# A change to a kernel

A Trainium2 kernel in Tile. Each change is traced through the code before it is run; then its result is given, and at the end why.

## The inputs

From the reference program:

~~~python
D_MODEL = 2048
BATCH = 1
SEQ = 256
DEPTH = 1
POOL_WIDTH = D_MODEL // 4
POOL_WINDOWS = (2, 4, 8, 16)
N_POOL_GROUPS = len(POOL_WINDOWS)
POOL_GROUP = POOL_WIDTH // N_POOL_GROUPS
RWKV_WIDTH = D_MODEL - POOL_WIDTH
HEAD_SIZE = 64
N_RWKV_HEADS = RWKV_WIDTH // HEAD_SIZE
DECAY_LORA = 64
AAA_LORA = 64
GATE_LORA = 224
RWKV_IN = 3 * RWKV_WIDTH + DECAY_LORA + AAA_LORA + GATE_LORA
IN_WIDTH = POOL_WIDTH + RWKV_IN
D_FF = 5632
MACARON_WEIGHT = 0.5
N_SUBLAYERS = 3
N_MOD = 3
NORM_EPS = 1e-6
LN_X_EPS = 1e-5 * HEAD_SIZE
kernel_name = 'hybrid_pool_rwkv7_macaron_block'
_drawn_inputs = setup_inputs
def setup_inputs(seed: int = 0) -> dict:
    key = jax.random.key(seed)
    ks = jax.random.split(key, 32)
    f32 = jnp.float32
    L, D = DEPTH, D_MODEL
    def nrm(k, shape, scale):
        return jax.random.normal(k, shape, f32) * scale
    return {
        'x': nrm(ks[0], (BATCH, SEQ, D), 1.0),
        'c': nrm(ks[1], (BATCH, D), 1.0),
        'w_ada': nrm(ks[2], (L, D, N_SUBLAYERS * N_MOD * D), 0.1 * D ** -0.5),
        'b_ada': nrm(ks[3], (L, N_SUBLAYERS * N_MOD * D), 0.02),
        'norm_pre': 1.0 + nrm(ks[4], (L, N_SUBLAYERS, D), 0.05),
        'norm_post': 1.0 + nrm(ks[5], (L, N_SUBLAYERS, D), 0.05),
        'ffn1_w_gate': nrm(ks[6], (L, D, D_FF), D ** -0.5),
        'ffn1_w_up': nrm(ks[7], (L, D, D_FF), D ** -0.5),
        'ffn1_w_down': nrm(ks[8], (L, D_FF, D), D_FF ** -0.5),
        'w_in': nrm(ks[9], (L, D, IN_WIDTH), D ** -0.5),
        'mu_shift': jax.random.uniform(ks[10], (L, RWKV_IN), f32, 0.0, 1.0),
        'pool_w': nrm(ks[11], (L, N_POOL_GROUPS, POOL_GROUP, POOL_GROUP), POOL_GROUP ** -0.5),
        'pool_scale': 1.0 + nrm(ks[12], (L, POOL_WIDTH), 0.1),
        'w0': jax.random.uniform(ks[13], (L, RWKV_WIDTH), f32, -6.0, 1.0),
        'w2': nrm(ks[14], (L, DECAY_LORA, RWKV_WIDTH), 0.1 * DECAY_LORA ** -0.5),
        'a0': nrm(ks[15], (L, RWKV_WIDTH), 0.1),
        'a2': nrm(ks[16], (L, AAA_LORA, RWKV_WIDTH), 0.5 * AAA_LORA ** -0.5),
        'g2': nrm(ks[17], (L, GATE_LORA, RWKV_WIDTH), GATE_LORA ** -0.5),
        'k_k': 0.85 + nrm(ks[18], (L, RWKV_WIDTH), 0.05),
        'k_a': 1.0 + nrm(ks[19], (L, RWKV_WIDTH), 0.05),
        'r_k': nrm(ks[20], (L, N_RWKV_HEADS, HEAD_SIZE), 0.1),
        'lnx_w': 1.0 + nrm(ks[21], (L, RWKV_WIDTH), 0.05),
        'lnx_b': nrm(ks[22], (L, RWKV_WIDTH), 0.02),
        'w_out': nrm(ks[23], (L, D, D), D ** -0.5),
        'ffn2_w_gate': nrm(ks[24], (L, D, D_FF), D ** -0.5),
        'ffn2_w_up': nrm(ks[25], (L, D, D_FF), D ** -0.5),
        'ffn2_w_down': nrm(ks[26], (L, D_FF, D), D_FF ** -0.5),
    }
def setup_inputs(seed=0):
    import zlib
    import numpy as np
    out = dict(_drawn_inputs(seed))
    spreads = {}
    factors = {'w2': 8.0, 'k_k': 2.977, 'lnx_b': 5.743}
    for name, (base, spread) in spreads.items():
        noise = np.random.default_rng([zlib.crc32(name.encode()), seed]).standard_normal(out[name].shape)
        drawn = base * np.exp(spread * noise) if base else spread * noise
        out[name] = jnp.asarray(drawn.astype(out[name].dtype))
    for name, factor in factors.items():
        out[name] = (out[name] * factor).astype(out[name].dtype)
    return out
~~~

## The kernel

This version passes the check below. Parts that the changes do not touch are left out, as marked.

~~~python
# ... lines 1 to 4 stand in the diff
import concourse.tile as tile
from concourse import mybir
from concourse.bass_utils import run_bass_kernel_spmd
F32 = mybir.dt.float32
F32R = mybir.dt.float32r
AF = mybir.ActivationFunctionType
ALU = mybir.AluOpType
PSUM = bass.MemoryType.PSUM
P = 128
T = 256
D = 2048
KD = D // P
# ... lines 17 to 30 left out
POOL_WINDOWS = (2, 4, 8, 16)
R = 1536
NP = R // P
RWKV_IN = 3 * R + 64 + 64 + 224
# ... lines 35 to 40 stand in the diff
                ("lmask", 2 * H), ("hmask", 2), ("eye", C), ("recip", 4 * 16),
                ("same", P), ("bmask", C // B), ("b32mask", H // B), ("imask", B))
def constant_pack():
    p, f = np.arange(P)[:, None], np.arange(P)[None, :]
    q, j = p % C, np.arange(C)[None, :]
    same = (p // C == f // C).astype(np.float32)
    levels = []
    o, i = p % H, np.arange(H)[None, :]
    for s in (8, 16):
        levels.append((o == i) | ((o // (2 * s) == i // (2 * s)) & (o % (2 * s) >= s) & (i % (2 * s) < s)))
    recip = np.concatenate([1.0 / np.minimum(np.arange(1, 17), w) for w in POOL_WINDOWS])
    parts = {
        "ident": p == f,
        "quads": p % 32 == np.arange(32)[None, :],
        "blocks": same,
        "center": (q == j) - 1.0 / C,
        "tri": same * (p <= f) * LOG_DECAY,
        "gmask": np.concatenate([q < j, q <= j], 1),
        "lmask": np.concatenate(levels, 1),
        "hmask": q // H == np.arange(2)[None, :],
        "eye": q == j,
        "recip": np.broadcast_to(recip, (P, 64)),
        "same": p // B == f // B,
        "bmask": q // B == np.arange(C // B)[None, :],
        "b32mask": p % H // B == np.arange(H // B)[None, :],
        "imask": q % B == np.arange(B)[None, :],
    }
    return np.ascontiguousarray(np.concatenate([parts[k].astype(np.float32) for k, _ in CONST_LAYOUT], 1))
class Block:
    def __init__(self, ctx, tc, I, out):
        self.ctx, self.tc, self.nc, self.I, self.out = ctx, tc, tc.nc, I, out
        pool = lambda name, bufs, **kw: ctx.enter_context(tc.tile_pool(name=name, bufs=bufs, **kw))
# ... lines 73 to 75 left out
        self.small = pool("small", 2)
        self.dram = pool("dram", 2, space=bass.MemoryType.DRAM)
        self.sxx, self.rpre, self.rpost, self.xbias, self.ybias, self.xz, self.rzz, self.up = ({} for _ in range(8))
# ... lines 79 to 84 left out
    def tile(self, pool, shape, dt=F32, tag=None, **kw):
        return pool.tile(shape, dt, tag=tag, name=self.name(tag), **kw)
# ... lines 87 to 92 left out
        at = 0
# ... lines 94 to 102 left out
    def load_columns(self, groups, psum):
# ... lines 104 to 118 left out
        for items, used in sets:
            st = self.work()[:, 0, :P]
# ... lines 121 to 139 left out
    def column(self, key, i):
        for off, take, ct, at in self.col[key]:
            if off <= i < off + take:
                return ct[:, at + i - off:at + i - off + 1]
        raise KeyError((key, i))
    def columns(self, key, i0, n):
        for off, take, ct, at in self.col[key]:
# ... lines 147 to 150 left out
        raw = self.tile(self.raws, [P, nkt, nc_], tag=tag, **({"bufs": bufs} if bufs else {}))
# ... lines 152 to 154 left out
    def split(self, raw, into=None):
        nc = self.nc
        shape = list(raw.shape)
# ... lines 158 to 175 left out
        ps = self.tile(psum, [P, 512], tag="mm")
# ... lines 177 to 198 left out
        per = 512 // width
# ... lines 200 to 202 left out
        for kk in range(k0, k0 + 4, per):
# ... lines 204 to 227 left out
                sums = self.tile(self.small, [P, 2 * n, 4], tag="sums")
# ... lines 229 to 254 left out
    def ln_exp(self, *args, **kw):
        a = self.nc.scalar.activation(*args, **kw)
        self.after(a, self.table, "activation table")
        return a
# ... lines 259 to 263 left out
        self.ln_exp(out, out, AF.Exp, scale=-0.5)
# ... lines 265 to 268 left out
        return self.tile(self.small, [P, 1], tag="row", bufs=32)
# ... lines 270 to 285 left out
    def pre_rows(self, tt, k0, n):
        cs = slice(k0 * P, (k0 + n) * P)
# ... lines 288 to 323 left out
    def post_begin(self, s, weight, more, psum, rows, junk):
# ... lines 325 to 331 left out
        ps = self.tile(psum, [P, 512], tag="mm")
        nc.tensor.transpose(ps[:KD, :P], g, self.ident)
        flat = self.tile(self.small, [KD, P], tag="grow", bufs=1)
# ... lines 335 to 337 left out
        for h, row in enumerate(rows):
            nc.scalar.dma_start(row, dram[h * 1024:(h + 1) * 1024].partition_broadcast(P))
        self.post_g, self.junk, self.more = rows, junk, more
        self.stats = self.tile(self.small, [P, 2, 3, 5], tag="stats")
        self.base, self.chain = {}, ([], [])
    def post_rows(self, cb, tt, c0, n, y, total=None):
        nc = self.nc
        cs = slice(cb * 512 + c0, cb * 512 + c0 + n)
# ... lines 346 to 349 left out
        st = lambda i: self.stats[:, tt, i, piece:piece + 1]
# ... lines 351 to 428 left out
    def row_bias(self, s, scale, bias):
        out, half = self.row(), self.row()
# ... lines 431 to 438 left out
        self.up[tt] = self.row()
# ... lines 440 to 444 left out
    def post_update(self, tt, k0, n):
        cs = slice(k0 * P, (k0 + n) * P)
        x = self.x[:, tt, cs]
        return self.nc.vector.scalar_tensor_tensor(x, self.y[:, tt, cs], self.rpost[tt], x, ALU.mult, ALU.add)
    def rows_mm(self, ps, tt, hi, lo, x, start, stop):
        nc = self.nc
        ts = slice(tt * P, (tt + 1) * P)
# ... lines 452 to 454 left out
    def rows_block(self, load, nkt, per, x, banks, apart, done, more=(), warm=None, wide=1):
# ... lines 456 to 458 left out
        def use(b, k0, hi, lo):
            tt, c0, n = parts[b]
            cs = slice(c0 % 512, c0 % 512 + n)
            for k in range(per):
                kt = k0 + k
# ... lines 464 to 488 left out
    def outer(self, blocks, loads, block, tick, piece):
        nc = self.nc
        for q, (b0, bn) in enumerate(blocks):
            block(b0, bn)
            for i, (w, c0, n, outs, parts) in enumerate(loads):
# ... lines 494 to 502 left out
                row, t0, t1 = outs, 0, KD - 1
                if parts is not None:
                    banks = [outs() for _ in parts]
                    row = [((2 * b + j) * P, bank[:, j, :], j == 0, j == 1) for b, bank in enumerate(banks)
                           for j in range(2)]
                    t0, t1 = k0, k0 + kn - 1
                for pc in range(0, kn, nk):
                    hi, lo = self.split(raw[:, pc:pc + nk, :])
                    for off, ps, first, last in row:
                        for k in range(nk):
                            kt = k0 + pc + k
                            cs = slice(off, off + P)
# ... lines 515 to 522 left out
    def ffn(self, wg, wu, wd, every, mm, actp, blocks, block, outer_tick, first, spill, spare, groups, post_begin, post_done, ahead):
# ... lines 524 to 527 left out
        bank = lambda: self.tile(mm, [P, 2, T], tag="mm")
        pair = lambda dt: self.tile(actp, [P, 2, 2, T], dt, tag="act")
        def tick(more=True):
# ... lines 531 to 534 left out
        def act(gate, up, spare=False):
# ... lines 536 to 569 left out
        for i, (gate, up) in enumerate(zip(*pss)):
# ... lines 571 to 574 left out
        for gi, n in enumerate(groups):
            for f in range(f0 if gi else first + spill, f0 + n, 2):
                pss = []
                for w in (wg, wu):
                    ps = [bank() for _ in range(2)]
                    pss.append(ps)
                    for kc in range(2):
                        raw = self.load(w, 8 * kc, 8, f * P, 2 * P)
                        tick()
                        for pc in range(2):
                            hi, lo = self.split(raw[:, 4 * pc:4 * pc + 4, :])
                            for c in range(2):
                                for k in range(4):
                                    kt = 8 * kc + 4 * pc + k
                                    cs = slice(c * P, (c + 1) * P)
# ... lines 590 to 593 left out
            if final:
                self.use_ln_exp([last])
                rows = [self.tile(actp, [P, 1024], tag="act") for _ in range(2)]
                junk = self.tile(actp, [P, 2, 512], tag="act")
                total = self.tile(actp, [P, 1024], tag="act")
                post_begin(rows, [junk[:, i, :] for i in range(2)])
            for cb in range(4):
                apart = final and cb == 3
                banks = [self.tile(mm, [P, 512], tag="mm") for _ in range(3 if apart else 2)]
# ... lines 603 to 606 left out
                def done(tt, c0, n, ps):
# ... lines 608 to 610 left out
                    elif final:
                        t = total[:, tt * 512 + c0:tt * 512 + c0 + n]
                        self.post_rows(cb, tt, c0, n, t, lambda: nc.vector.tensor_tensor(t, y, ps, ALU.add))
                    else:
                        nc.vector.tensor_tensor(y, y, ps, ALU.add)
                    if apart and c0 + n == 512:
                        post_done(tt)
                self.rows_block(load, n, 2, lambda k: acts[k], banks, apart, done, warm=mm if ahead else None)
            f0 += n
            acts = []
    def load_x(self, tt):
        self.nc.sync.dma_start(self.x[:, tt, :], self.I["x"][tt * P:(tt + 1) * P, :])
    def store(self, tt):
        for q in range(4):
            self.post_update(tt, 4 * q, 4)
            cs = slice(q * 512, (q + 1) * 512)
            self.nc.sync.dma_start(self.out[tt * P:(tt + 1) * P, cs], self.x[:, tt, cs])
    def shift(self, out, ps, key, i):
        nc = self.nc
        nc.scalar.activation(out, ps, AF.Copy, scale=self.column("1-" + key, i))
        nc.vector.scalar_tensor_tensor(out[:, 1:], ps[:, :T - 1], self.column(key, i), out[:, 1:],
                                       ALU.mult, ALU.add)
    def dense(self, w, c0, n, x, cb):
        ps = self.tile(self.mm, [P, 2, T], tag="mm")
        for kc in range(2):
            raw = self.load(w, 8 * kc, 8, c0, n * P)
            self.tick()
            for pc in range(4):
                hi, lo = self.split(raw[:, 2 * pc:2 * pc + 2, :])
                for c in range(n):
                    for k in range(2):
                        kt = 8 * kc + 2 * pc + k
                        cs = slice(c * P, (c + 1) * P)
                        self.mm3(ps[:, c, :], hi[:, k, cs], lo[:, k, cs], x[:, kt], kt == 0 and c == 0,
                                 kt == KD - 1 and c == n - 1)
# ... lines 646 to 651 left out
    def mixer(self, ctx):
        nc, tc, I = self.nc, self.tc, self.I
        pool = lambda name, bufs, **kw: ctx.enter_context(tc.tile_pool(name=name, bufs=bufs, **kw))
        self.chunks, self.every = 0, ADA_MIXER
        self.mm = pool("mmx", 2, space=PSUM)
        self.pa = pool("pa", 1, space=PSUM)
# ... lines 658 to 665 stand in the diff
        xa = self.tile(self.w1, [P, T], tag="xa")
# ... lines 667 to 695 stand in the diff
        banks = [bank(t) for t in ("sa", "ga", "pb", "zb", "sb")]
        loads = [(w_in, lora0, 352, [(0, banks[0][:, 0, :], True, False), (P, banks[0][:, 1, :], False, True),
                                     (352 - P, banks[1][:, 0, :], True, True)], None)]
        for which in range(3):
            loads.append((w_in, POOL_WIDTH + which * R, 2 * P,
                          [(i * P, banks[2 + which][:, i, :], i == 0, i == 1) for i in range(2)], None))
        self.outer(BLOCKS, loads, lambda k0, n: self.next_block(1, k0, n, self.mm), lambda q, i: self.tick() if q >= 3 else None, 512)
        for i in range(3):
            lora(i, banks[i // 2][:, i % 2, :])
        self.use_ln_exp(last)
        self.xw, self.xa, self.xg = xw, xa, xg
        for i in range(2):
            for which in range(3):
                take(which, i, banks[2 + which][:, i, :])
        for g in range(NP // 2):
            lw = self.load_lora(g)
            if g:
                for which in range(3):
# ... lines 714 to 726 stand in the diff
            y = self.yT[:, k, :]
            nc.scalar.copy(self.hT[:, k, 0, :], y)
            nc.vector.tensor_tensor(self.hT[:, k, 1, :], y, self.hT[:, k, 0, :].bitcast(F32), ALU.subtract)
# ... lines 730 to 736 stand in the diff
            banks = [row(t) for t in tags]
            if q == 3:
                self.ada_finish(((7, 6), ADA_AHEAD), self.mm)
            w = 2 if q == 0 else 1
            def load(kc):
                raw = self.load(I["w_out"], 4 // w * kc, 4 // w, q * 512, w * 512)
                self.tick()
# ... lines 744 to 757 stand in the diff
        nc.scalar.copy(u[:, PAD:], ps)
        cur, step = u, 1
        while step < win:
            nxt = s[0] if cur is not s[0] else s[1]
            nc.vector.tensor_tensor(nxt[:, PAD:], cur[:, PAD:], cur[:, PAD - step:PAD + T - step], ALU.add)
            cur, step = nxt, 2 * step
        pooled = s[0] if cur is not s[0] else s[1]
        head, rest = slice(PAD, PAD + 16), slice(PAD + 16, PAD + T)
        nc.vector.scalar_tensor_tensor(pooled[:, rest], cur[:, rest], 1.0 / win, u[:, rest], ALU.mult, ALU.subtract)
        nc.vector.tensor_tensor(pooled[:, head], cur[:, head], self.recip[:, i * 16:(i + 1) * 16], ALU.mult)
        nc.vector.tensor_tensor(pooled[:, head], pooled[:, head], u[:, head], ALU.subtract)
        po = self.tile(self.pa, [P, 512], tag="sa")[:, :T]
        nc.tensor.matmul(po, pw, pooled[:, PAD:], start=True, stop=True)
        nc.scalar.activation(self.yT[:, i, :], po, AF.Copy, scale=self.column("pool_scale", i))
# ... lines 772 to 779 stand in the diff
        nc.sync.dma_start(a2[C:, :], I["a2"][:, cs])
        nc.sync.dma_start(g2[:, 0, :], I["g2"][:P, cs])
# ... lines 782 to 1010 stand in the diff
        self.x = self.tile(self.big, [P, 2, D], tag="x")
        self.y = self.tile(self.big, [P, 2, D], tag="y")
        self.yT = self.y.rearrange("p t (k c) -> p (t k) c", c=T)
        self.hT = self.tile(self.big, [P, KD, 2, T], F32R, tag="hT")
        self.col = {}
        vec = lambda *names: [(n, I[n]) for n in names]
# ... lines 1017 to 1022 left out
        for i in range(5):
# ... lines 1024 to 1026 left out
            if i == 1:
                self.load_columns(vec("norm_pre", "norm_post", "pool_scale", "k_k"), mm)
                self.load_columns([("b_ada", I["b_ada"][:P * P])], mm)
            if i < 4:
                self.ada_step(mm)
        for tt in range(2):
            self.pre_begin(tt)
    def begin_rest(self, mm):
        nc, I = self.nc, self.I
        nc.sync.dma_start(self.consts[:, P + 32:], I["consts"][:, P + 32:])
        self.load_columns([("b_ada_tail", I["b_ada"][P * P:])] + [(n, I[n]) for n in ("a0", "k_a", "r_k", "lnx_w", "lnx_b")]
                          + [("mu_shift", I["mu_shift"][:38 * P]), ("mu_tail", I["mu_shift"][RWKV_IN - P:])], mm)
        self.col["b_ada"] += [(P + off, take, ct, at) for off, take, ct, at in self.col["b_ada_tail"]]
    def phase(self, ctx, raws, split, ada_bufs, split_ahead=0):
# ... lines 1041 to 1043 left out
        self.raws = ctx.enter_context(tc.tile_pool(name=self.name("raws"), bufs=raws))
        if split:
            self.split_pool = ctx.enter_context(tc.tile_pool(name=self.name("split"), bufs=split))
    def ffn_pools(self, ctx):
        tc = self.tc
        self.phase(ctx, 4, 4, 4)
        work = ctx.enter_context(tc.tile_pool(name=self.name("work"), bufs=2))
        self.work = lambda: self.tile(work, [P, 4, T], tag="work")
        self.work_as = lambda dt: self.tile(work, [P, 2, 2, T], dt, tag="work")
        mm = ctx.enter_context(tc.tile_pool(name=self.name("mm"), bufs=8, space=PSUM))
        return mm, ctx.enter_context(tc.tile_pool(name=self.name("act"), bufs=8))
    def run(self):
        I = self.I
        self.constants()
        with ExitStack() as ph:
            mm, actp = self.ffn_pools(ph)
            self.begin(mm)
            def block(k0, n):
                q = [b[0] for b in FIRST_BLOCKS].index(k0)
                self.ada_finish(((1, 0), q), mm)
                for tt in range(2):
                    self.pre_rows(tt, k0, n)
                self.pre_block(0, k0, n, mm)
# ... lines 1067 to 1072 left out
            self.ffn(I["ffn1_w_gate"], I["ffn1_w_up"], I["ffn1_w_down"], ADA_FFN1, mm, actp, FIRST_BLOCKS, block, tick,
# ... lines 1074 to 1078 left out
        with ExitStack() as ph:
            mm, actp = self.ffn_pools(ph)
            def block(k0, n):
                self.ada_finish(((7, 6), [b[0] for b in FIRST_BLOCKS].index(k0)), mm)
                self.next_block(2, k0, n, mm)
# ... lines 1084 to 1086 left out
            self.ffn(I["ffn2_w_gate"], I["ffn2_w_up"], I["ffn2_w_down"], ADA_FFN2, mm, actp, FIRST_BLOCKS,
                     block, tick, FF_OUTER, FF_SPILL, (FF_SPILL + FF_OUTER) // 2 - 8, GROUPS,
                     lambda *a: (self.ada_finish((8,), mm), self.post_begin(2, 0.5, False, mm, *a)),
                     self.store, False)
NAMES = ("x", "c", "w_ada", "b_ada", "norm_pre", "norm_post", "ffn1_w_gate", "ffn1_w_up", "ffn1_w_down",
         "w_in", "mu_shift", "pool_w", "pool_scale", "w0", "w2", "a0", "a2", "g2", "k_k", "k_a", "r_k",
         "lnx_w", "lnx_b", "w_out", "ffn2_w_gate", "ffn2_w_up", "ffn2_w_down")
FLAT = {"c", "b_ada", "norm_pre", "norm_post", "mu_shift", "pool_scale", "w0", "a0", "k_k", "k_a", "r_k",
        "lnx_w", "lnx_b"}
def host_layout(inputs):
    arrays = {}
    for n in NAMES:
        a = np.asarray(inputs[n])[0]
        arrays[n] = np.ascontiguousarray(a.reshape(-1) if n in FLAT else a)
    arrays["consts"] = constant_pack()
# ... lines 1102 to 1108 stand in the diff
        Block(ctx, tc, I, out).run()
    r = run_bass_kernel_spmd(nc, [{f"in_{n}_dram": a for n, a in arrays.items()}], core_ids=[0])
    return np.asarray(r.results[0]["out_0_dram"]).reshape(1, T, D)
~~~

## The check

Each version is built for the chip and then run in the instruction-level simulator with its race detector on. The run must end, and the outputs must be finite and agree with the reference within bounds. A version can fail by a data race, a semaphore race, a deadlock, NaN or inf, wrong values, a read of memory that it has not written, or a refusal by the build. The simulator fills memory that was never written with NaN and refuses most reads of bytes that still belong to an earlier tile. Tile gives a tile its slot at its first write; tiles of one tag take their slots in the order in which the code first writes them, while other ready work may be reordered; a deadlock over slots is found when the kernel is built.

## Change 1, to the kernel above

~~~diff
--- before.py
+++ after.py
@@ -1,4 +1,5 @@
 from contextlib import ExitStack, nullcontext
+from itertools import cycle
 import numpy as np
 import concourse.bacc as bacc
 import concourse.bass as bass
@@ -35,6 +36,7 @@
 C = 64
 H = C // 2
 NC = T // C
+U = 2 * NC
 B = 8
 LOG_DECAY = -float(np.exp(-0.5))
 CONST_LAYOUT = (("ident", P), ("quads", 32), ("blocks", P), ("center", C), ("tri", P), ("gmask", P),
@@ -658,8 +660,12 @@
         self.w1 = pool("w1", 1)
         self.w2p = pool("w2p", 2)
         self.split_pool = pool("splitx", 4)
-        self.gp = pool("gp", 3)
-        self.work = lambda: self.tile(self.gp, [P, 4, T], tag="G")
+        self.gp = pool("gp", 2)
+        works = cycle((("G", self.gp), ("SV", self.w2p), ("ar", self.w2p)))
+        def work():
+            tag, place = next(works)
+            return self.tile(place, [P, 4, T], tag=tag)
+        self.work = work
         w_in = I["w_in"]
         lora0 = POOL_WIDTH + 3 * R
         xw = self.tile(self.w1, [C + 1, T], tag="xw")
@@ -667,29 +673,26 @@
         xg = self.tile(self.w1, [P, 2, T], tag="xg")
         nc.vector.memset(xw[C:C + 1, :], 1.0)
         last = []
-        self.pool_w = self.tile(self.w1, [P, len(POOL_WINDOWS), P], tag="pool_w")
-        nc.scalar.dma_start(self.pool_w, I["pool_w"].rearrange("i p c -> p i c"))
         def lora(i, ps):
             if i == 0:
                 self.shift(xa, ps, "mu_shift", 36)
                 last.append(nc.scalar.activation(xw[:C, :], xa[:C, :], AF.Tanh))
             else:
                 key, j = (("mu_shift", 37), ("mu_tail", 0))[i - 1]
-                t = self.tile(self.small, [P, T], tag="t1", bufs=4)
+                t = self.tile(self.w2p, [P, T], tag="t1", bufs=4)
                 self.shift(t, ps, key, j)
                 last.append(nc.scalar.activation(xg[:, i - 1, :], t, AF.Sigmoid))
         state, rkv = {}, {}
         def take(which, j, ps):
-            t = self.tile(self.w2p, [P, T], tag="rkv"[which], bufs=4)
+            g, i = divmod(j, 2)
+            if i == 0:
+                rkv[g, which] = self.tile(self.w2p, [P, 2 * T], tag="rkv"[which])
             with self.tc.high_priority(1000):
-                self.shift(t, ps, "mu_shift", which * NP + j)
-            rkv[j, which] = t
-        def stage(n, extra=None):
+                self.shift(rkv[g, which][:, i * T:(i + 1) * T], ps, "mu_shift", which * NP + j)
+        def stage(g, extra=None):
             runs = [extra] if extra else []
-            if n - 1 in state:
-                runs.insert(0, self.rwkv_m(n - 1, state[n - 1]))
-            if n - 2 in state:
-                runs.insert(0, self.rwkv_b(n - 2, state[n - 2]))
+            if g:
+                runs.insert(0, self.rwkv_b(g - 1, state[g - 1]))
             while runs:
                 runs = [run for run in runs if next(run, self) is not self]
         bank = lambda tag: self.tile(self.pa, [P, 2, T], tag=tag)
@@ -714,13 +717,11 @@
                     self.split_ahead = 3000 if g == 1 and which < 1 else 300
                     self.dense(w_in, POOL_WIDTH + which * R + g * 2 * P, 2, self.hT,
                                lambda i, ps: take(which, 2 * g + i, ps))
-            for i in range(2):
-                j = 2 * g + i
-                new = {}
-                stage(j, self.rwkv_a(new, j, *(rkv[j, w] for w in range(3)), lw, i))
-                state[j] = new
-        stage(NP)
-        stage(NP + 1)
+            state[g] = {}
+            stage(g, self.rwkv_a(state[g], g, *(rkv[g, w] for w in range(3)), lw))
+        self.pool_w = self.tile(self.w2p, [P, len(POOL_WINDOWS), P], tag="Wi", bufs=1)
+        nc.sync.dma_start(self.pool_w, I["pool_w"].rearrange("i p c -> p i c"))
+        stage(NP // 2)
         for h in range(2):
             self.dense(w_in, h * 2 * P, 2, self.hT, lambda i, ps: self.pool_branch(2 * h + i, ps))
         for k in range(KD):
@@ -730,7 +731,7 @@
         self.ada_finish((5,), self.mm)
         self.every = ADA_OUT
         rows = [self.tile(self.gp, [P, 1024], tag="G") for _ in range(2)]
-        junk = self.tile(self.gp, [P, 2, 512], tag="G")
+        junk = self.tile(self.w2p, [P, 2, 512], tag="bt", bufs=1)
         self.post_begin(1, 1.0, True, self.mm, rows, [junk[:, i, :] for i in range(2)])
         row = lambda t: self.tile(self.mm if t == "mm" else self.pa, [P, 512], tag=t)
         for q, tags in ((0, ("mm", "mm", "sa", "ga")), (2, ("pb", "zb")), (3, ("sb", "y", "mm"))):
@@ -744,14 +745,14 @@
                 return raw
             def done(tt, c0, n, ps):
                 self.post_rows(q + c0 // 512, tt, c0 % 512, n, ps)
-            place = lambda tags: lambda shape: [self.tile(self.w2p, shape, F32R, tag=t, bufs=3 if t == "ar" else 2) for t in tags]
-            more = [place(t) for t in (("SV", "S0"), ("ar", "bk")) * 2]
+            place = lambda tags: lambda shape: [self.tile(self.w2p, shape, F32R, tag=t) for t in tags]
+            more = [place(t) for t in (("SV", "X"), ("ar", "bv")) * 2]
             self.rows_block(load, KD, 1, lambda k: self.hT[:, k], banks, q == 3, done, more, self.mm, w)
     def pool_branch(self, i, ps):
         nc, win = self.nc, POOL_WINDOWS[i]
         PAD = 16
         pw = self.pool_w[:, i, :]
-        work = self.tile(self.gp, [P, 2, NC, P], tag="G").rearrange("p a c t -> p (a c t)")
+        work = self.tile(self.gp, [P, 4 * T], tag="G")
         u, *s = [work[:, n * (PAD + T):(n + 1) * (PAD + T)] for n in range(3)]
         for t in [u] + s:
             nc.vector.memset(t[:, :PAD], 0.0)
@@ -772,8 +773,8 @@
     def load_lora(self, g):
         nc, I = self.nc, self.I
         cs = slice(g * 2 * P, (g + 1) * 2 * P)
-        w2 = self.tile(self.w2p, [C + 1, 2 * P], tag="lw2")
-        a2 = self.tile(self.w2p, [P, 2 * P], tag="la2")
+        w2 = self.tile(self.w2p, [C + 1, 2 * P], tag="lw2", bufs=1)
+        a2 = self.tile(self.w2p, [P, 2 * P], tag="la2", bufs=1)
         g2 = self.tile(self.w2p, [P, 2, 2 * P], tag="lg2")
         nc.sync.dma_start(w2[:C, :], I["w2"][:, cs])
         nc.sync.dma_start(w2[C:C + 1, :], I["w0"][cs].rearrange("(n p) -> n p", n=1))
@@ -782,229 +783,241 @@
         self.later(nc.vector.memset(g2[:32, 1, :], 0.0))
         nc.sync.dma_start(g2[32:, 1, :], I["g2"][P:, cs])
         return w2, a2, g2
-    def rwkv_a(self, st, j, r, k, v, lw, i):
+    def bank(self, tag):
+        return self.tile(self.pa, [P, 512], tag=tag)
+    def rwkv_a(self, st, g, r, k, v, lw):
         nc = self.nc
         w2, a2, g2 = lw
-        cs = slice(i * P, (i + 1) * P)
         hs = (slice(0, C), slice(C, P))
-        t1 = lambda: self.tile(self.small, [P, T], tag="t1", bufs=4)
-        sa = lambda: self.tile(self.pa, [P, 512], tag="sa")
-        ga = lambda: self.tile(self.pa, [P, 512], tag="ga")
-        ch = lambda t: t.rearrange("p (c t) -> p c t", c=NC)
-        ps = sa()
+        js = (2 * g, 2 * g + 1)
+        half = lambda t, i: t[:, i * T:(i + 1) * T]
+        t1 = lambda: self.tile(self.w2p, [P, 2 * T], tag="t1", bufs=4)
+        ch = lambda t: t.rearrange("p (u t) -> p u t", u=U)
+        ps, pa = self.bank("sa"), self.bank("ga")
         for tt in range(2):
-            nc.tensor.matmul(ps[:, tt * P:(tt + 1) * P], self.xw[:, tt * P:(tt + 1) * P], w2[:, cs],
+            nc.tensor.matmul(ps[:, tt * 2 * P:(tt + 1) * 2 * P], self.xw[:, tt * P:(tt + 1) * P], w2,
                              start=True, stop=True)
-        nc.tensor.matmul(ps[:, T:], a2[C:, cs], self.xa[C:, :], start=True, stop=True)
-        e = self.tile(self.w2p, [P, 2 * T], tag="sig", bufs=1)
-        self.ln_exp(e[:, :T], ps[:, :T], AF.Exp, scale=-1.0)
-        self.ln_exp(e[:, T:], ps[:, T:], AF.Exp, scale=-1.0, bias=self.column("-a0", j))
+        for i in range(2):
+            nc.tensor.matmul(half(pa, i), a2[C:, i * P:(i + 1) * P], self.xa[C:, :], start=True, stop=True)
+        e = self.tile(self.w2p, [P, 4 * T], tag="bk", bufs=1)
+        sg, a = e[:, :2 * T], e[:, 2 * T:]
+        self.ln_exp(sg, ps, AF.Exp, scale=-1.0)
+        for i in range(2):
+            self.ln_exp(half(a, i), half(pa, i), AF.Exp, scale=-1.0, bias=self.column("-a0", js[i]))
         self.ln_exp(e, e, AF.Ln, bias=1.0)
         self.ln_exp(e, e, AF.Exp, scale=-1.0)
-        sg, a = e[:, :T], e[:, T:]
-        yield
-        k_k = self.column("k_k", j)
+        yield
         sq = t1()
-        nc.scalar.activation(sq, k, AF.Square, scale=k_k)
-        ps = sa()
-        L, ns = ps[:, :T], ps[:, T:]
-        for tt in range(2):
-            nc.tensor.matmul(L[:, tt * P:(tt + 1) * P], sg[:, tt * P:(tt + 1) * P], self.tri, start=True, stop=True)
+        for i in range(2):
+            nc.scalar.activation(half(sq, i), half(k, i), AF.Square, scale=self.column("k_k", js[i]))
+        L, ns = self.bank("sa"), self.bank("ga")
+        for i in range(2):
+            for tt in range(2):
+                nc.tensor.matmul(L[:, i * T + tt * P:i * T + (tt + 1) * P],
+                                 sg[:, (2 * tt + i) * P:(2 * tt + i + 1) * P], self.tri, start=True, stop=True)
         nc.tensor.matmul(ns, self.blocks, sq, start=True, stop=True)
-        W = self.tile(self.w2p, [P, NC, C + 1], tag="W")
+        W = self.tile(self.w2p, [P, U, C + 1], tag="W", bufs=1)
         nc.vector.memset(W[:, :, 0:1], 1.0)
         self.ln_exp(W[:, :, 1:], ch(L), AF.Exp)
-        Wi = self.tile(self.w2p, [P, T], tag="Wi", bufs=1)
+        Wi = self.tile(self.w2p, [P, 2 * T], tag="Wi", bufs=1)
         self.ln_exp(Wi, L, AF.Exp, scale=-1.0)
         n2, nrm = t1(), t1()
         nc.vector.tensor_scalar(n2, ns, 1e-24, None, ALU.max)
         self.rsqrt(nrm, None, n2, sq, None, None)
-        kk = self.tile(self.w2p, [P, T], tag="kk", bufs=1)
-        nc.vector.scalar_tensor_tensor(kk, k, k_k, nrm, ALU.mult, ALU.mult)
+        kk = self.tile(self.w2p, [P, 2 * T], tag="kk", bufs=1)
         kp = t1()
-        nc.scalar.activation(kp, a, AF.Identity, bias=self.column("1-k_a", j), scale=self.column("k_a", j))
+        for i in range(2):
+            nc.vector.scalar_tensor_tensor(half(kk, i), half(k, i), self.column("k_k", js[i]), half(nrm, i),
+                                           ALU.mult, ALU.mult)
+            nc.scalar.activation(half(kp, i), half(a, i), AF.Identity, bias=self.column("1-k_a", js[i]),
+                                 scale=self.column("k_a", js[i]))
         nc.vector.tensor_tensor(kp, kp, k, ALU.mult)
         yield
-        ar = self.tile(self.w2p, [P, NC, 2, C], tag="ar", bufs=3)
+        ar = self.tile(self.w2p, [P, U, 2, C], tag="ar")
         nc.vector.tensor_tensor(ar[:, :, 0, :], ch(kk), W[:, :, :C], ALU.mult)
         nc.vector.tensor_tensor(ar[:, :, 1, :], ch(r), W[:, :, 1:], ALU.mult)
         nc.vector.tensor_tensor(kk, kk, a, ALU.mult)
-        bk = self.tile(self.w2p, [P, NC, 3, C], tag="bk")
+        bk = self.tile(self.w2p, [P, U, 3, C], tag="bk", bufs=1)
         nc.vector.tensor_tensor(bk[:, :, 0, :], ch(kp), ch(Wi), ALU.mult)
         nc.scalar.copy(bk[:, :, 2, :], bk[:, :, 0, :])
         nc.vector.scalar_tensor_tensor(bk[:, :, 1, :], ch(kk), -1.0, ch(Wi), ALU.mult, ALU.mult)
-        pairs = [[bk[hs[h], c, 1 - h:3 - h, :].rearrange("p a t -> p (a t)") for c in range(NC)] for h in range(2)]
-        G = self.tile(self.gp, [P, 2, NC, P], tag="G")
-        T1 = self.tile(self.w2p, [P, NC, C], tag="T1")
+        pairs = [[bk[hs[h], u, 1 - h:3 - h, :].rearrange("p a t -> p (a t)") for u in range(U)] for h in range(2)]
+        wc = self.tile(self.w2p, [P, U, 1], tag="wc")
+        nc.vector.tensor_copy(wc, W[:, :, C:])
+        yield
+        G = self.tile(self.gp, [P, 2, U, P], tag="G")
+        T1 = self.tile(self.w2p, [P, U, C], tag="T1", bufs=1)
         gm = self.gmask.unsqueeze(1).broadcast_to([P, NC, P])
-        eye = self.eye.unsqueeze(1).broadcast_to([P, NC, C])
-        banks = [bank().rearrange("p (c t) -> p c t", c=NC) for bank in (ga, sa)]
-        for c in range(NC):
-            for h in range(2):
-                nc.tensor.matmul(banks[h][:, c, :], pairs[h][c],
-                                 ar[hs[h], c].rearrange("p a t -> p (a t)"), start=True, stop=True)
+        eye = self.eye.unsqueeze(1).broadcast_to([P, U, C])
+        for i, tags in enumerate((("ga", "sa"), ("zb", "pb"))):
+            banks = [self.bank(t).rearrange("p (c t) -> p c t", c=NC) for t in tags]
+            us = range(i * NC, (i + 1) * NC)
+            for c, u in enumerate(us):
+                for h in range(2):
+                    nc.tensor.matmul(banks[h][:, c, :], pairs[h][u],
+                                     ar[hs[h], u].rearrange("p a t -> p (a t)"), start=True, stop=True)
+            for h in (1, 0):
+                nc.vector.tensor_tensor(G[:, h, us[0]:us[0] + NC], banks[h], gm, ALU.mult)
         for h in (1, 0):
-            nc.vector.tensor_tensor(G[:, h], banks[h], gm, ALU.mult)
             nc.vector.tensor_tensor(T1[hs[h]], G[hs[h], h, :, :C], eye[hs[h]], ALU.add)
-            nc.scalar.copy(G[hs[h], h, :, :C], ar[hs[h], :, 0, :])
         yield
         rk = t1()
-        nc.vector.scalar_tensor_tensor(rk, r, self.column("r_k", j), kp, ALU.mult, ALU.mult)
-        ps = sa()[:, :T]
+        for i in range(2):
+            nc.vector.scalar_tensor_tensor(half(rk, i), half(r, i), self.column("r_k", js[i]), half(kp, i),
+                                           ALU.mult, ALU.mult)
+        ps = self.bank("sa")
         nc.tensor.matmul(ps, self.blocks, rk, start=True, stop=True)
-        bv = self.tile(self.w2p, [P, T], tag="bv", bufs=3)
+        bv = self.tile(self.w2p, [P, 2 * T], tag="bv")
         nc.vector.tensor_tensor(bv, ps, v, ALU.mult)
-        st.update(G=G, ar=ar, W=W, bv=bv, g2=g2, cs=cs, T1=T1, pairs=pairs, v=v)
-        yield
-    def rwkv_m(self, j, st):
-        nc = self.nc
-        T1, pairs, v, W = (st[n] for n in ("T1", "pairs", "v", "W"))
-        hs = (slice(0, C), slice(C, P))
-        units = [(c, h) for c in range(NC) for h in range(2)]
-        pb = lambda: self.tile(self.pa, [P, 512], tag="pb")
-        zb = lambda: self.tile(self.pa, [P, 512], tag="zb")
-        ch = lambda t: t.rearrange("p (c t) -> p c t", c=NC)
+        yield
         NB = C // B
-        blk = lambda t: t.rearrange("p c (b t) -> p c b t", b=NB)
-        bm = self.bmask.unsqueeze(1).unsqueeze(3).broadcast_to([P, NC, NB, B])
-        ex = self.tile(self.w2p, [P, NC, NB, B], tag="pm")
+        blk = lambda t: t.rearrange("p u (b t) -> p u b t", b=NB)
+        bm = self.bmask.unsqueeze(1).unsqueeze(3).broadcast_to([P, U, NB, B])
+        ex = self.tile(self.w2p, [P, U, NB, B], tag="pm")
         nc.vector.tensor_tensor(ex, blk(T1), bm, ALU.mult)
-        comp = self.tile(self.w1, [P, NC, B], tag="comp")
-        nc.vector.tensor_reduce(comp, ex.rearrange("p c b t -> p c t b"), mybir.AxisListType.X, ALU.add)
-        dg = self.tile(self.w2p, [P, NC, B, B], tag="pm")
-        nc.vector.tensor_tensor(dg, comp.unsqueeze(2).broadcast_to([P, NC, B, B]),
-                                self.imask.unsqueeze(1).unsqueeze(3).broadcast_to([P, NC, B, B]), ALU.mult)
-        bt = self.tile(self.w2p, [P, NC, P], tag="bt")
-        for h, bank in enumerate((zb, pb)):
-            ps = ch(bank()[:, :T])
-            for c in range(NC):
-                nc.tensor.transpose(ps[:, c, :], pairs[h][c], self.ident[hs[h], hs[h]])
-            nc.scalar.copy(bt[:, :, hs[h]], ps)
-        ps = pb()[:, :NC * B * B]
-        nc.tensor.matmul(ps, self.same, dg.rearrange("p c s t -> p (c s t)"), start=True, stop=True)
-        ps = ps.rearrange("p (c s t) -> p c s t", c=NC, s=B)
-        x = self.tile(self.w1, [P, NC, B], tag="x")
-        nc.vector.tensor_copy(x, self.imask.unsqueeze(1).broadcast_to([P, NC, B]))
+        comp = self.tile(self.w1, [P, U, B], tag="comp")
+        nc.vector.tensor_reduce(comp, ex.rearrange("p u b t -> p u t b"), mybir.AxisListType.X, ALU.add)
+        dg = self.tile(self.w2p, [P, U, B, B], tag="pm")
+        nc.vector.tensor_tensor(dg, comp.unsqueeze(2).broadcast_to([P, U, B, B]),
+                                self.imask.unsqueeze(1).unsqueeze(3).broadcast_to([P, U, B, B]), ALU.mult)
+        ps = self.bank("pb")
+        nc.tensor.matmul(ps, self.same, dg.rearrange("p u s t -> p (u s t)"), start=True, stop=True)
+        ps = ps.rearrange("p (u s t) -> p u s t", u=U, s=B)
+        x = self.tile(self.w1, [P, U, B], tag="x")
+        nc.vector.tensor_copy(x, self.imask.unsqueeze(1).broadcast_to([P, U, B]))
         for s_ in range(B - 1):
             n = B - 1 - s_
-            tmp = self.tile(self.w1, [P, NC, B], tag="xt")
+            tmp = self.tile(self.w1, [P, U, B], tag="xt")
             nc.vector.tensor_tensor(tmp[:, :, :n], ps[:, :, s_, s_ + 1:],
-                                    x[:, :, s_:s_ + 1].broadcast_to([P, NC, n]), ALU.mult)
+                                    x[:, :, s_:s_ + 1].broadcast_to([P, U, n]), ALU.mult)
             nc.vector.tensor_tensor(x[:, :, s_ + 1:], x[:, :, s_ + 1:], tmp[:, :, :n], ALU.add)
-        yield
-        SV = self.tile(self.w2p, [P, NC, 2, C], tag="SV")
-        S0 = self.tile(self.w2p, [P, NC, 2, C], tag="S0")
-        ps = ch(zb()[:, :T])
-        for c, h in units:
-            nc.tensor.matmul(ps[hs[1 - h], c], v[hs[h], c * C:(c + 1) * C], self.center[hs[h]], start=True, stop=True)
+            if s_ == 2:
+                yield
+        yield
+        SV = self.tile(self.w2p, [P, U, 2, C], tag="SV")
+        ps = ch(self.bank("zb"))
+        units = [(u, h) for u in range(U) for h in range(2)]
+        for u, h in units:
+            nc.tensor.matmul(ps[hs[1 - h], u], v[hs[h], u * C:(u + 1) * C], self.center[hs[h]], start=True, stop=True)
         for h in range(2):
             nc.scalar.copy(SV[hs[1 - h], :, h, :], ps[hs[1 - h]])
-            nc.scalar.copy(S0[hs[1 - h], :, h, :], ps[hs[1 - h]])
-        wc = self.tile(self.w2p, [P, NC, 1], tag="wc")
-        nc.vector.tensor_copy(wc, W[:, :, C:])
         yield
         quads = [slice(q * H, (q + 1) * H) for q in range(4)]
-        flat = lambda t: t.rearrange("p c t -> p (c t)")
-        four = lambda bank: bank()[:, :NC * H].rearrange("p (c t) -> p c t", c=NC)
-        block = lambda q, c: T1[quads[q], c, q % 2 * H:q % 2 * H + H]
-        z = lambda t: self.tile(self.w2p, [P, NC, H], tag=t)
+        flat = lambda t: t.rearrange("p u t -> p (u t)")
+        four = lambda tag: self.bank(tag)[:, :U * H].rearrange("p (u t) -> p u t", u=U)
+        block = lambda q, u: T1[quads[q], u, q % 2 * H:q % 2 * H + H]
+        z = lambda t: self.tile(self.w2p, [P, U, H], tag=t)
         Z1 = z("Z1")
         nc.vector.tensor_tensor(
-            Z1.rearrange("p c (b t) -> p c b t", t=B), x.unsqueeze(2).broadcast_to([P, NC, H // B, B]),
-            self.b32mask.unsqueeze(1).unsqueeze(3).broadcast_to([P, NC, H // B, B]), ALU.mult)
+            Z1.rearrange("p u (b t) -> p u b t", t=B), x.unsqueeze(2).broadcast_to([P, U, H // B, B]),
+            self.b32mask.unsqueeze(1).unsqueeze(3).broadcast_to([P, U, H // B, B]), ALU.mult)
         Z0 = z("Z0")
         nc.vector.transpose(flat(Z0), flat(Z1))
         for n in range(2):
             yield
-            ps = four(pb)
-            for c in range(NC):
+            ps = four("pb")
+            for u in range(U):
                 for q in range(4):
-                    nc.tensor.matmul(ps[quads[q], c], block(q, c), Z0[quads[q], c], start=True, stop=True)
+                    nc.tensor.matmul(ps[quads[q], u], block(q, u), Z0[quads[q], u], start=True, stop=True)
             pm = z("pm")
-            nc.vector.tensor_tensor(pm, ps, self.lmask[:, n * H:(n + 1) * H].unsqueeze(1).broadcast_to([P, NC, H]),
+            nc.vector.tensor_tensor(pm, ps, self.lmask[:, n * H:(n + 1) * H].unsqueeze(1).broadcast_to([P, U, H]),
                                     ALU.mult)
             yield
-            ps = four(zb)
-            for c in range(NC):
+            ps = four("zb")
+            for u in range(U):
                 for q in range(4):
-                    nc.tensor.matmul(ps[quads[q], c], Z1[quads[q], c], pm[quads[q], c], start=True, stop=True)
+                    nc.tensor.matmul(ps[quads[q], u], Z1[quads[q], u], pm[quads[q], u], start=True, stop=True)
             Z0 = z("Z0")
             nc.scalar.copy(Z0, ps)
             Z1 = z("Z1")
             nc.vector.transpose(flat(Z1), flat(Z0))
-        X = self.tile(self.w2p, [P, NC, C], tag="X")
-        nc.vector.tensor_tensor(X.rearrange("p c (a t) -> p c a t", a=2), Z1.unsqueeze(2).broadcast_to([P, NC, 2, H]),
-                                self.hmask.unsqueeze(1).unsqueeze(3).broadcast_to([P, NC, 2, H]), ALU.mult)
+        X = self.tile(self.w2p, [P, U, C], tag="X")
+        nc.vector.tensor_tensor(X.rearrange("p u (a t) -> p u a t", a=2), Z1.unsqueeze(2).broadcast_to([P, U, 2, H]),
+                                self.hmask.unsqueeze(1).unsqueeze(3).broadcast_to([P, U, 2, H]), ALU.mult)
         yield
         up, dn = quads[::2], quads[1::2]
-        ps = four(pb)
-        for c, h in units:
-            nc.tensor.matmul(ps[dn[h], c], T1[up[h], c, H:], Z0[up[h], c], start=True, stop=True)
+        ps = four("pb")
+        for u, h in units:
+            nc.tensor.matmul(ps[dn[h], u], T1[up[h], u, H:], Z0[up[h], u], start=True, stop=True)
         pm = z("pm")
         nc.scalar.copy(pm[dn[0]], ps[dn[0]])
         nc.vector.tensor_copy(pm[dn[1]], ps[dn[1]])
         yield
-        ps = four(zb)
-        for c, h in [(c, 1 - h) for c, h in units]:
-            nc.tensor.matmul(ps[up[h], c], pm[dn[h], c], Z1[dn[h], c], start=True, stop=True)
+        ps = four("zb")
+        for u, h in [(u, 1 - h) for u, h in units]:
+            nc.tensor.matmul(ps[up[h], u], pm[dn[h], u], Z1[dn[h], u], start=True, stop=True)
         nc.scalar.copy(X[up[0], :, H:], ps[up[0]])
         nc.vector.tensor_copy(X[up[1], :, H:], ps[up[1]])
         yield
-        st.update(X=X, SV=SV, S0=S0, bt=bt, W=wc)
-    def rwkv_b(self, j, st):
-        nc = self.nc
-        G, ar, X, SV, S0, bt, W = (st[n] for n in ("G", "ar", "X", "SV", "S0", "bt", "W"))
+        bt = self.tile(self.w2p, [P, U, P], tag="bt", bufs=1)
+        for h, tag in enumerate(("zb", "pb")):
+            ps = ch(self.bank(tag))
+            for u in range(U):
+                nc.tensor.transpose(ps[:, u, :], pairs[h][u], self.ident[hs[h], hs[h]])
+            nc.scalar.copy(bt[:, :, hs[h]], ps)
+        st.update(G=G, ar=ar, bv=bv, g2=g2, X=X, SV=SV, bt=bt, wc=wc)
+        yield
+    def rwkv_b(self, g, st):
+        nc = self.nc
+        G, ar, X, SV, bt, wc, bv, g2 = (st[n] for n in ("G", "ar", "X", "SV", "bt", "wc", "bv", "g2"))
         hs = (slice(0, C), slice(C, P))
-        sb = lambda n: self.tile(self.pa, [P, 512], tag="sb")[:, :n]
-        t2 = lambda: self.tile(self.w2p, [P, T], tag="t2", bufs=3)
-        yp = self.tile(self.pa, [P, 512], tag="y")[:, :T]
+        half = lambda t, i: t[:, i * T:(i + 1) * T]
+        t2 = lambda: self.tile(self.w2p, [P, 2 * T], tag="t2", bufs=3)
+        yp = self.bank("y")
+        sb = self.bank("sb").rearrange("p (r i t) -> p r i t", r=4, i=2)
+        units = [(i, h) for i in range(2) for h in range(2)]
+        by_chunk = lambda t: t.rearrange("p (i c) a t -> p i c a t", i=2)
+        S = None
         for c in range(NC):
-            ps = sb(C)
-            for h in range(2):
-                q = hs[1 - h] if c == 0 else slice(0, P)
-                nc.tensor.matmul(ps[hs[h]], G[q, h, c, :C], S0[q, c, h, :], start=True, stop=True)
-            rh = self.tile(self.w2p, [P, C], tag="rh")
-            nc.scalar.copy(rh, ps)
+            rhs = sb[:, c % 2]
+            for i, h in units:
+                u = i * NC + c
+                nc.tensor.matmul(rhs[hs[h], i], G[hs[1 - h], h, u, :C], SV[hs[1 - h], u, h, :], start=True, stop=c == 0)
+                if c:
+                    nc.tensor.matmul(rhs[hs[h], i], ar[hs[h], u, 0, :], S[hs[h], i, :], start=False, stop=True)
+            rh = self.tile(self.w2p, [P, 2, C], tag="rh")
+            nc.scalar.copy(rh, rhs)
             yield
-            ps = sb(C)
-            for h in range(2):
-                nc.tensor.matmul(ps[hs[h]], X[hs[h], c], rh[hs[h]], start=True, stop=True)
-            nc.scalar.copy(SV[hs[0], c, 0, :], ps[hs[0]])
-            nc.vector.tensor_copy(SV[hs[1], c, 1, :], ps[hs[1]])
+            for i, h in units:
+                nc.tensor.matmul(sb[hs[h], 2, i], X[hs[h], i * NC + c], rh[hs[h], i], start=True, stop=True)
+            nc.scalar.copy(by_chunk(SV)[hs[0], :, c, 0, :], sb[hs[0], 2])
+            nc.vector.tensor_copy(by_chunk(SV)[hs[1], :, c, 1, :], sb[hs[1], 2])
             yield
+            old = S
             if c < NC - 1:
+                for i, h in units:
+                    u = i * NC + c
+                    if c:
+                        nc.tensor.matmul(sb[hs[h], 3, i], self.ident[hs[h], hs[h]], S[hs[h], i, :], start=True, stop=False)
+                    nc.tensor.matmul(sb[hs[h], 3, i], bt[:, u, hs[h]], SV[:, u, h, :], start=c == 0, stop=True)
+                S = self.tile(self.w2p, [P, 2, C], tag="S")
+                nc.vector.tensor_tensor(S, sb[:, 3], wc.rearrange("p (i c) o -> p i c o", i=2)[:, :, c, :]
+                                        .broadcast_to([P, 2, C]), ALU.mult)
+            for i, h in units:
+                u, y = i * NC + c, half(yp, i)[hs[h], c * C:(c + 1) * C]
                 if c:
-                    sw = self.tile(self.w2p, [P, C], tag="sw", bufs=1)
-                    for h in range(2):
-                        nc.scalar.activation(sw[hs[h], :], S0[hs[h], c, h, :], AF.Copy, scale=W[hs[h], c, :])
-                ps = sb(C)
-                for h in (1, 0):
-                    nc.tensor.matmul(ps[hs[h]], bt[:, c, hs[h]], SV[:, c, h, :], start=True, stop=True)
-                for h in range(2):
-                    if c == 0:
-                        nc.scalar.activation(S0[hs[h], 1, h, :], ps[hs[h]], AF.Copy, scale=W[hs[h], c, :])
-                    else:
-                        nc.vector.scalar_tensor_tensor(S0[hs[h], c + 1, h, :], ps[hs[h]], W[hs[h], c, :],
-                                                       sw[hs[h], :], ALU.mult, ALU.add)
-            ts = slice(c * C, (c + 1) * C)
-            for h in (1, 0):
-                nc.tensor.matmul(yp[hs[h], ts], SV[:, c, h, :], G[:, h, c, C:], start=True, stop=c == 0)
-            if c > 0:
-                for h in (1, 0):
-                    nc.tensor.matmul(yp[hs[h], ts], S0[hs[h], c, h, :], ar[hs[h], c, 1, :], start=False, stop=True)
+                    nc.tensor.matmul(y, old[hs[h], i, :], ar[hs[h], u, 1, :], start=True, stop=False)
+                nc.tensor.matmul(y, SV[:, u, h, :], G[:, h, u, C:], start=c == 0, stop=True)
             yield
         sq = t2()
         nc.scalar.activation(sq, yp, AF.Square)
-        ps = sb(T)
+        ps = self.bank("sb")
         nc.tensor.matmul(ps, self.blocks, sq, start=True, stop=True)
         var, inv = t2(), t2()
         self.rsqrt(inv, ps, var, sq, 1.0 / C, LN_EPS)
-        nc.vector.scalar_tensor_tensor(inv, yp, self.column("lnx_w", j), inv, ALU.mult, ALU.mult)
-        nc.vector.scalar_tensor_tensor(inv, inv, self.column("lnx_b", j), st["bv"], ALU.add, ALU.add)
-        ps = sb(T)
-        for kt in range(2):
-            nc.tensor.matmul(ps, st["g2"][:, kt, st["cs"]], self.xg[:, kt, :], start=kt == 0, stop=kt == 1)
-        nc.vector.tensor_tensor(self.yT[:, 4 + j, :], inv, ps, ALU.mult)
+        yield
+        for i in range(2):
+            nc.vector.scalar_tensor_tensor(half(inv, i), half(yp, i), self.column("lnx_w", 2 * g + i), half(inv, i),
+                                           ALU.mult, ALU.mult)
+            nc.vector.scalar_tensor_tensor(half(inv, i), half(inv, i), self.column("lnx_b", 2 * g + i), half(bv, i),
+                                           ALU.add, ALU.add)
+        ps = self.bank("sb")
+        for i in range(2):
+            for kt in range(2):
+                nc.tensor.matmul(half(ps, i), g2[:, kt, i * P:(i + 1) * P], self.xg[:, kt, :],
+                                 start=kt == 0, stop=kt == 1)
+        nc.vector.tensor_tensor(self.yT[:, 4 + 2 * g:6 + 2 * g, :], inv.rearrange("p (i t) -> p i t", i=2),
+                                ps.rearrange("p (i t) -> p i t", i=2), ALU.mult)
         yield
     def begin(self, mm):
         nc, I = self.nc, self.I
@@ -1102,7 +1115,7 @@
     return arrays
 def kernel(**inputs):
     arrays = host_layout(inputs)
-    nc = bacc.Bacc("TRN2", target_bir_lowering=False, num_devices=1)
+    nc = bacc.Bacc("TRN2", target_bir_lowering=False, num_devices=1, dynamic_dma_scratch_size=1024)
     I = {n: nc.dram_tensor(f"in_{n}_dram", a.shape, F32, kind="ExternalInput").ap() for n, a in arrays.items()}
     out = nc.dram_tensor("out_0_dram", (T, D), F32, kind="ExternalOutput").ap()
     with tile.TileContext(nc) as tc, ExitStack() as ctx:
~~~

### Trace

1. Hunks in order.
- Imports `cycle`; `U = 2 * NC` = 8.
- `gp` drops to 2 bufs; `work` rotates over tags G, SV, ar; `pool_w` moves to tag Wi, loaded late; `t1` moves to `w2p`; `take` fills [P, 512] pair tiles; `stage` runs `rwkv_b(g-1)` beside `rwkv_a(g)`.
- `junk` goes to tag bt; `more` uses SV, X, ar, bv; `lw2`, `la2` get bufs=1.
- `rwkv_a` absorbs `rwkv_m`, 8 units, banks sa, ga, zb, pb; `e` shares tag bk (bufs=1) with `bk`.
- `rwkv_b`: one sb tile with four 128-column regions, new state tile S, accumulation groups replace S0.
- DMA scratch shrinks to 1024 bytes.

2. Slots with bufs=1. `e` is last read through `a` by `tensor_tensor(kk, kk, a, ALU.mult)`; the next line allocates `bk`, first written from `kp` and `Wi`. No later read of `e` exists, so the slot frees in time. `pool_w` takes Wi after group 5's last read `ch(Wi)`. W is last read by the `wc` copy in the same group.

3. Tag t1, 4 slots: sq, n2, nrm, kp, then rk. rk needs one released; sq, n2 and nrm have no reader after the `kk` lines. Closed by that order.

4. Tag bt, bufs=1: does `rwkv_a(g)` write bt while `rwkv_b(g-1)` still needs it? Segments of `rwkv_b`: three per chunk, 12 in the chunk loop; the last bt read is at c=2, segment 9. Segments of `rwkv_a`: yields 1 to 5 up to bv, 6 at `s_ == 2`, 7, 8 (SV), 9 to 12 in the n loop, 13 X, 14, 15, bt in 16. The write is traced seven rounds after the last read and the reads do not depend on group g. SV, G, ar, X, bv and wc hold two live groups in two slots; b(g-2) ended in the previous stage. `work` callers other than `load_columns` are left out.

5. PSUM count: mmx 2, plus sa, ga, pb, zb, sb, y = 8 banks. New matmul widths: 256 for `w2`, 512 for `ns`, rk, `dg` (8·8·8) and sq, each one bank. L block (i, tt) reads `sg` column (2tt+i)·128, matching `ps` written at tt·256 with w2's 256 columns. Indices agree.

6. Written bits in sb. The Trainium skill, "PSUM — Partial Sum Buffer", states that a first matmul clears bits over the bank on the quadrants it writes. For c=1, unit (0,0): G matmul start=True on partitions 0-63, columns 128-191, followed at once by the ar matmul start=False on the same place, so it adds. Unit (1,0) clears those bits again only after the group closed; data stays. Region 3 and `yp` pair start and accumulate back to back in the same way. At c=0 every matmul has start=True. Arithmetic: the old product over 128 rows equals G(other half)·SV plus ar·S0, since the removed copy put `ar[hs[h], :, 0, :]` into `G[hs[h], h, :, :C]`; (S + bt·SV)·wc equals the old ps·W + S0·W. `old` is the state before the update. Values follow the old code.

7. Who writes SV before `SV[:, u, h, :]` is read in full? Half 1-h comes from the centre copy in `rwkv_a`, half h from `by_chunk(SV)[hs[h], :, c, h, :]` in the same chunk. Both are present. `rh` copies region c%2, fully written by four units.

8. Row tiles into one bank. The same page warns that two TensorE writes from different row tiles of one tiling mode into one bank × quadrant raise a collision, and the Trainium skill, "TensorE: Matmul & The Clock Gate", states that matmuls on distinct row groups run concurrently, ordered only in start and end. The row tile is the operands' start partition.
Old code at c>0: one matmul over `slice(0, P)` per half; at c=0 rows 64-127 wrote partitions 0-63 and rows 0-63 wrote 64-127, different quadrants. The G banks in `rwkv_a` and the bt transposes give each h its own bank.
New code, c=1, unit (i=0, h=0):
`matmul(rhs[hs[0], 0], G[hs[1], 0, 1, :C], SV[hs[1], 1, 0, :], start=True)`: rows 64-127, output partitions 0-63, bank sb.
`matmul(rhs[hs[0], 0], ar[hs[0], 1, 0, :], S[hs[0], 0, :], start=False)`: rows 0-63, the same output, 64 fp32 columns.
Both are 64×64 tiles, adjacent on TensorE, different row tiles, same bank, quadrants 0 and 1, same bytes. Does anything separate them? The second waits for S from VectorE, written in chunk 0's third segment; that wait concerns S only and says nothing of the first matmul's completion. The first reads G and SV halves ready since `rwkv_a`. For unit (1,0), S is already met, so nothing but queue order lies between the pair. Tile gives two TensorE instructions queue order only. The overlap is therefore unguarded, and it repeats for c=1..3, four units, six groups.

9. Other new pairs. Region 3: `ident[hs[h]]` (64 rows) followed by `bt[:, u]` (128 rows) share rows, as the `yp` pair does; the row groups overlap. Region 2: rows hs[h] to partitions hs[h], distinct quadrants per h. Centre matmuls: rows h always to partitions 1-h. Across regions at c=0, region 0 (rows 1-h) and region 2 (rows h) are separated by the `rh` copy, which the second reads. ScalarE and VectorE copies of `sb[hs[0], 2]` and `sb[hs[1], 2]` lie in different quadrants, and Tile serialises them besides.

10. SBUF, per partition in KiB, w2p: t1 8, r/k/v 12, lw2 1, la2 1, lg2 4, bk 6, W 2.03, Wi 2, kk 2, ar 8, wc small, T1 2, bv 4, pm 4, SV 8, Z0/Z1 4, X 4, bt 4, rh 1, S 1, t2 6: about 84, larger if split tiles in X or bv exceed 2 KiB. gp 16. The raws, split and big pools are partly left out, so the total cannot be formed; the scratch cut frees about 15 KiB. No printed DMA is issued from GpSimd; the loader lines are left out.

11. Weighing. Slots, bits and values close. The open fault is step 8: the G matmul on rows 64-127 and the ar matmul on rows 0-63 write the same sb region with queue order alone, first met in `rwkv_b(0)` at c=1. A space refusal would come earlier but is not shown by the printed lines. The forecast is a PSUM bank conflict between row tiles.

Verdict before the run: it fails with a data race (chance of passing: 27 in 100).

### Result

The version failed with a data race.

~~~text
PsumBankConflict: PSUM bank conflict (core 0): PE WRITE(sb_1472_9174) and the earlier PE WRITE(sb_1472_9174) both use PSUM bank 6, partitions 0-31, and nothing orders them: the earlier instruction is PE instruction #5646 and engine PE is only synchronized with PE instructions through #5636. PSUM collision: two Tensor Engine matmuls from different row tiles (stationary operands at SBUF partitions 64 and 0, tiling mode 64x64) write the same PSUM bank quadrant (partitions 0-63 and 0-63) without ordering. The PE array runs different row tiles of one tiling mode concurrently; on trn2 this is NRT error 1004 (PSUM_COLLISION) at 4 or more fp32 columns per matmul and silently wrong sums at 1-2 columns.
Prior Instruction I-9249 :  PE Matmult wait:S[DVE_49]>=958 out=[dt.float32@sb_1472_9174_set+128:[[512, 64], [1, 64]]] in=[dt.float32@SV_1382_8499_set+65664:[[1024, 64], [1, 64]], dt.float32@G_1361_8433_set+131200:[[2048, 64], [1, 64]]] start_tensor_calc=True stop_tensor_calc=False tile_size=(64, 64) tile_position=(64, 0) 
Current Instruction I-9250 :  PE Matmult out=[dt.float32@sb_1472_9174_set+128:[[512, 64], [1, 64]]] in=[dt.float32@S_1486_9233_set:[[128, 64], [1, 64]], dt.float32@ar_1358_8423_set+128:[[1024, 64], [1, 64]]] start_tensor_calc=False stop_tensor_calc=True tile_size=(64, 64) tile_position=(0, 0) 
~~~

## Trying a fix

Step 8 found it. I-9249 is the `G` matmul at row 64 and I-9250 the `ar` matmul at row 0, both on bank 6, `sb` region 1; PE is synchronized only through #5636. The repair must form this sum in one 128-row matmul, since all eight banks are taken.

~~~diff
--- before.py
+++ after.py
@@ -861,4 +861,5 @@
         for h in (1, 0):
             nc.vector.tensor_tensor(T1[hs[h]], G[hs[h], h, :, :C], eye[hs[h]], ALU.add)
+            nc.scalar.copy(G[hs[h], h, :, :C], ar[hs[h], :, 0, :])
         yield
         rk = t1()
@@ -973,7 +974,6 @@
             for i, h in units:
                 u = i * NC + c
-                nc.tensor.matmul(rhs[hs[h], i], G[hs[1 - h], h, u, :C], SV[hs[1 - h], u, h, :], start=True, stop=c == 0)
-                if c:
-                    nc.tensor.matmul(rhs[hs[h], i], ar[hs[h], u, 0, :], S[hs[h], i, :], start=False, stop=True)
+                q = slice(0, P) if c else hs[1 - h]
+                nc.tensor.matmul(rhs[hs[h], i], G[q, h, u, :C], SV[q, u, h, :], start=True, stop=True)
             rh = self.tile(self.w2p, [P, 2, C], tag="rh")
             nc.scalar.copy(rh, rhs)
@@ -994,4 +994,6 @@
                 nc.vector.tensor_tensor(S, sb[:, 3], wc.rearrange("p (i c) o -> p i c o", i=2)[:, :, c, :]
                                         .broadcast_to([P, 2, C]), ALU.mult)
+                for h in range(2):
+                    nc.scalar.copy(by_chunk(SV)[hs[h], :, c + 1, h, :], S[hs[h]])
             for i, h in units:
                 u, y = i * NC + c, half(yp, i)[hs[h], c * C:(c + 1) * C]
~~~

For c above 0, `rhs` gets one matmul over all rows: `ar` sits in the half of `G` already used for `T1`, the state in the half of `SV` that the solved values replace after the read. Other pairs keep one row tile per quadrant or wait on the `rh` copy. No tile, slot or bank is added. The remaining risk is a fault later in the run that the stop at `rwkv_b(0)` hid, in the pooling or output code. Chance of passing: 84 in 100.

The patched version passed the check.

The run confirms that the sum closes in one 128-row matmul and that the stop hid no later fault that the check sees; the patched version was not run on a chip. The patch cures the fault. It gives up the two-matmul sum into `sb`, restores the `ar` copy and adds two state copies in each chunk but the last. "Other pairs keep one row tile per quadrant or wait on the `rh` copy" leaves out region 3 and `yp` for c above 0, where a 64-row and a 128-row matmul write the same quadrants. "The repair must form this sum in one 128-row matmul" is too strong: a wait between the two, or a layout giving both one row tile, also serves.

## Why change 1 failed

The rule comes from the message and from the Trainium skill, "PSUM — Partial Sum Buffer", which agree: different row tiles of one tiling mode may not write one bank × quadrant unordered. The kernel before the change had one matmul over `slice(0, P)` here, fed by the copy of `ar[hs[h], :, 0, :]` into `G` that the change removed.

By that page a chip reports error 1004 at 4 or more columns, and these write 64 (not run).

The trace in hindsight. Step 8 decided it. One sentence there is false: "The second waits for S from VectorE". I-9250 carries no wait; the VectorE wait stands on I-9249, so unit (0,0) already had queue order alone.

Steps 3 and 4 rested partly on left-out lines (`rsqrt`, the `work` callers), and step 10 on left-out pools. The build went through, which settles the space and slot doubts. Step 9's 64-row and 128-row pairs in region 3 and `yp` stand unchanged in the patched version, which passed; on a chip they are not run. The trace named no second fault, and the run showed none.

To carry over. When two matmuls write one PSUM bank × quadrant, whether or not they write the same bytes, compare the start partitions of their operands. Different row tiles of one tiling mode can collide there unless a wait, direct or through another engine, or an explicit drain orders the later matmul after the earlier one's completion. Splitting a 128-row matmul into two 64-row matmuls that accumulate is one way to make such a pair.
